# A change to a kernel

A Trainium2 kernel in raw Bass. Each change is traced through the code before it is run; then its result is given, and at the end why.

## The inputs

From the reference program:

~~~python
D_MODEL = 1024
BATCH = 1
SEQ = 512
DEPTH = 1
GRID_W = 64
CTX_LEN = 256
FF_HALF = 2816
F_GROUPS = 4
F_GROUP_DIM = 128
F_WIDTH = F_GROUPS * F_GROUP_DIM
M_HEADS = 4
M_HEAD_DIM = 256
M_WIDTH = M_HEADS * M_HEAD_DIM
CONV_K = 3
CHUNK = 128
N_ADA = 9
EPS = 1e-6
COL_F = 0
COL_Q = COL_F + F_WIDTH
COL_K = COL_Q + M_WIDTH
COL_V = COL_K + M_WIDTH
COL_O = COL_V + M_WIDTH
COL_GATES = COL_O + M_WIDTH
COL_BR = COL_GATES + 4 * M_HEADS
IN_WIDTH = COL_BR + 2 * D_MODEL
DN_HEADS = 8
DN_HEAD_DIM = 128
DN_DIM = DN_HEADS * DN_HEAD_DIM
DN_CHUNK = 64
CONV_WIDTH = 4
SGU_GROUPS = 8
SGU_GROUP_DIM = 128
SGU_DIM = SGU_GROUPS * SGU_GROUP_DIM
SGU_CHUNK = 128
N_GROUPS = 4
EXPERTS_PER_GROUP = 4
N_EXPERTS = N_GROUPS * EXPERTS_PER_GROUP
TOP_K_IN_GROUP = 2
EXPERT_FF = 256
DEEPNORM_ALPHA = (2.0 * DEPTH) ** 0.25
DEEPNORM_BETA = (8.0 * DEPTH) ** -0.25
LN_EPS = 1e-5
NORM_EPS = 1e-6
PROJ_SIZES = (3 * DN_DIM, DN_DIM, DN_HEADS, DN_HEADS, 2 * SGU_DIM, D_MODEL, D_MODEL)
def setup_inputs(seed=0):
    out = dict(first_inputs(seed))
    for name, value in second_inputs(seed + 1).items():
        if name != "x":
            out[name + "_2"] = value
    return out
def setup_inputs(seed=0):
    import zlib
    import numpy as np
    out = dict(_drawn_inputs(seed))
    spreads = {}
    factors = {'conv_b': 36.957,
     'head_g': 2.782,
     'sgu_ln_g_2': 5.486,
     'sgu_ln_b_2': 30.532,
     'router_group_b_2': 6.702,
     'router_expert_b_2': 29.398,
     'ln2_b_2': 2.851,
     'dn_norm_g_2': 2.803,
     'spatial_b_2': 2.76}
    for name, (base, spread) in spreads.items():
        noise = np.random.default_rng([zlib.crc32(name.encode()), seed]).standard_normal(out[name].shape)
        drawn = base * np.exp(spread * noise) if base else spread * noise
        out[name] = __import__('jax').numpy.asarray(drawn.astype(out[name].dtype))
    for name, factor in factors.items():
        out[name] = (out[name] * factor).astype(out[name].dtype)
    return out
~~~

## The kernel

This version passes the check below. Parts that the changes do not touch are left out, as marked.

~~~python
import numpy as np
import concourse.bass as bass
from concourse import mybir
F32 = mybir.dt.float32
F32R = mybir.dt.float32r
ALU = mybir.AluOpType
ACT = mybir.ActivationFunctionType
ds = bass.ds
P = 128
D = 1024
KT = D // P
T = 512
TC = 256
W = T + TC
FFH = 2816
HTILES = FFH // P // 2
ADA = 9
MH = 4
DH = 256
# ... lines 20 to 24 left out
EPS = 1e-6
LN_EPS = 1e-5
# ... lines 27 to 31 left out
RING_RAW, RING_W = 6, 6
ALPHA = 2.0 ** 0.25
# ... lines 34 to 39 left out
TMP = CONST + 4608
MAIN = TMP + 5 * W * 4 + 1024
# ... lines 42 to 46 left out
PARAM_AT = {}
_at = 0
for _n, _s in PARAM_SIZES:
    PARAM_AT[_n] = _at
# ... lines 51 to 58 left out
START = {}
# ... lines 60 to 66 left out
class Stage:
    def __init__(self, e, name):
        self.e, self.nc, self.name, self.used = e, e.nc, name, []
    def sem(self, name):
        s = self.nc.alloc_semaphore(f"{self.name}_{name}")
        self.used.append(s)
        return s
    def sb(self, name, shape, offset, dt=F32):
        size = int(np.prod(shape[1:])) * 4
        assert offset + size <= LIMIT, (self.name, name, offset + size - LIMIT)
        return self.nc.alloc_sbuf_tensor_at(f"{self.name}_{name}", shape, dt, offset=offset)
    def close(self):
        for s in self.used:
            self.nc.gpsimd.sem_clear(s)
        for s in self.e.cleared:
            self.nc.release_semaphore(s)
        self.e.cleared = self.used
def slots(eng, a, b, body, straight=False):
    at = 0
    for name, n, _ in STREAM:
# ... lines 87 to 103 left out
    sp, e.loaded_upto = (e.loaded_upto, min(upto + 2, NSLOTS)), max(e.loaded_upto, min(upto + 2, NSLOTS))
# ... lines 105 to 114 left out
def feed_pool(e, pool, span):
# ... lines 116 to 144 left out
        at = (n * kt + k) * P
# ... lines 146 to 157 left out
        bank = e.bank[2 * p + t // 2] if t < NCH else e.bank[4 + p]
# ... lines 159 to 166 left out
def parts_of(w):
    return [(slice(0, T), 0)] + ([(slice(T, W), 1)] if w == W else [])
NSTRIP = 4
SLOT = 2 * P
EARLY = 9
PER_STEP = 3
class Conditioning:
    def __init__(self, e):
        self.e, self.st = e, Stage(e, "cond")
        self.SC = self.st.sb("sc", [P, KT, 32], MAIN + 141312)
        self.PS = self.st.sb("ps", [P, 2], MAIN + 142336)
        self.ring = [self.st.sb(f"ring{r}", [P, KT * SLOT], MAIN + r * 8192) for r in range(PER_STEP)]
        self.part = [self.st.sb(f"part{r}", [P, SLOT], TMP + 4 * W * 4 + r * SLOT * 4) for r in range(4)]
        self.landed = [self.st.sem(f"landed{r}") for r in range(PER_STEP)]
        self.used, self.parted, self.turned, self.mixed, self.chain = (
            self.st.sem(n) for n in ("used", "parted", "turned", "mixed", "chain"))
        self.steps = (ADA * D // SLOT - EARLY) // PER_STEP
        assert EARLY + PER_STEP * self.steps == ADA * D // SLOT
    def product(self, out, w):
        for k in range(KT):
            q = 32 * (k % NSTRIP)
            last = self.e.nc.tensor.matmul(out[q:q + 32, :], self.SC[:, k, :], w[:, k * SLOT:(k + 1) * SLOT],
                                           start=k < NSTRIP, stop=k >= KT - NSTRIP)
        return last
    def turn(self, out, part):
        for t in range(2):
            last = self.e.nc.tensor.matmul(out[:, 2 * t:2 * t + 2], part[:, t * P:(t + 1) * P], self.PS[:, :],
                                           start=True, stop=True)
        return last
    def shift(self, n0, n, src):
        at = PARAM_AT["b_ada"] + 2 * n0
        return self.e.nc.vector.tensor_tensor(
            self.e.mods[:, 2 * n0:2 * (n0 + n), :], src.rearrange("p (m s) -> p m s", s=2),
            self.e.params[:, at:at + 2 * n].unsqueeze(2).to_broadcast([P, 2 * n, 2]), ALU.add)
    def gains(self, before, after):
        e, V = self.e, self.e.nc.vector
# ... lines 203 to 212 left out
    def out(self, r):
        return self.e.bank[6 + r // 2][:, (r % 2) * SLOT:(r % 2 + 1) * SLOT]
    def sp(self, sp, i):
        for r in range(PER_STEP):
            if i > 1:
                sp.wait_ge(self.used, PER_STEP * (i - 2) + r + 1)
            sp.dma_start(self.ring[r][:, :], self.e.dram["w_ada"][EARLY + PER_STEP * (i - 1) + r]
                         ).then_inc(self.landed[r], 16)
    def pe(self, pe, i):
        if i > 1:
            pe.wait_ge(self.parted, PER_STEP * (i - 1))
            for r in range(PER_STEP):
                n = PER_STEP * (i - 2) + r
                last = self.turn(self.e.bank[7][:, SLOT + 4 * r:SLOT + 4 * r + 4], self.part[n % 4])
            last.then_inc(self.turned, 1)
        if i <= self.steps:
            for r in range(PER_STEP):
                pe.wait_ge(self.landed[r], 16 * i)
                if i > 1 and r == PER_STEP - 1:
                    pe.wait_ge(self.mixed, i - 1)
                self.product(self.out(r), self.ring[r]).then_inc(self.used, 1)
    def act(self, act, i):
        if i <= self.steps:
            for r in range(PER_STEP):
                n = PER_STEP * (i - 1) + r
                act.wait_ge(self.used, PER_STEP * i)
                if n >= 4:
                    act.wait_ge(self.turned, (n - 4) // PER_STEP + 1)
                self.e.nc.scalar.activation(self.part[n % 4][:, :], self.out(r), ACT.Copy).then_inc(self.parted, 1)
    def dve(self, dve, i):
        if i > 1:
            dve.wait_ge(self.turned, i - 1)
            self.shift(EARLY + PER_STEP * (i - 2), PER_STEP, self.e.bank[7][:, SLOT:SLOT + 4 * PER_STEP]
                       ).then_inc(self.mixed, 1)
# ... lines 247 to 355 stand in the diff
        if squares:
            self.sq = [st.sb(f"run_sq{r}", [P, w], TMP + r * W * 4) for r in range(2)]
            self.squared = st.sem("run_squared")
        self.acc = st.sb("run_acc", [P, w], TMP + 4 * W * 4)
        self.summed = st.sem("run_summed")
    def dve_start(self, dve):
        self.e.nc.vector.memset(self.acc[:, :], 0.0).then_inc(self.summed, 1)
    def act(self, act, y, i, p, g):
        if self.squares:
            act.wait_ge(self.e.acc_free, g + 1)
            self.e.nc.scalar.activation(self.sq[p][:, :], y, ACT.Square).then_inc(self.squared, 1)
    def dve(self, dve, y, i, p, g):
        if self.squares:
            dve.wait_ge(self.squared, i + 1)
        else:
            dve.wait_ge(self.e.acc_free, g + 1)
        dve.wait_ge(self.summed, i + 1)
        self.e.nc.vector.tensor_tensor(self.acc[:, :], self.acc[:, :], self.sq[p][:, :] if self.squares else y, ALU.add
                                       ).then_inc(self.summed, 1)
class NormFront:
    def __init__(self, e, name, w, y, uh, ul, acc=None, post=None, pre=None, rstd=None, store=None):
        self.e, self.st, self.w, self.y, self.uh, self.ul = e, Stage(e, name), w, y, uh, ul
        self.acc, self.post, self.pre, self.store = acc, post, pre, store
        self.t = [self.st.sb(f"t{r}", [P, w], TMP + r * W * 4) for r in range(2)]
        self.sq = [self.st.sb(f"sq{r}", [P, w], TMP + (2 + r) * W * 4) for r in range(2)]
        self.ring = self.t + self.sq
        self.r = rstd if rstd is not None else self.st.sb("r", [P, w], TMP + 4 * W * 4)
        self.mean_ready, self.std_ready, self.rstd_ready, self.scaled, self.added, self.squared, self.sq_summed, \
            self.normed, self.hi_ready, self.lo_ready, self.stored = (self.st.sem(n) for n in (
                "mean_ready", "std_ready", "rstd_ready", "scaled", "added", "squared", "sq_summed", "normed",
                "hi_ready", "lo_ready", "stored"))
    def sp(self, sp):
        if self.store is not None:
            sp.wait_ge(self.added, KT)
            sp.dma_start(self.store, self.y[:, :, 0:T]).then_inc(self.stored, 16)
            sp.wait_ge(self.stored, 16)
    def pe(self, pe):
# ... lines 393 to 398 left out
        last.then_inc(self.mean_ready, 1)
        if self.pre is not None:
            pe.wait_ge(self.std_ready, 1)
            for k in range(KT):
                pe.wait_ge(self.squared, k + 1)
# ... lines 404 to 407 left out
    def act(self, act):
        nc, e = self.e.nc, self.e
        def root():
            for c, s in parts_of(self.w):
                last = nc.scalar.activation(self.r[:, c], e.bank[6 + s][:, 0:c.stop - c.start], ACT.Sqrt,
                                            bias=e.eps[:, 0:1])
# ... lines 414 to 428 left out
        if self.pre is not None:
            for k in range(KT):
                act.wait_ge(self.normed, k + 1)
                for c, s in parts_of(self.w):
                    last = nc.scalar.activation(self.uh[:, k, c], self.ring[k % 4][:, c], ACT.Identity,
                                                bias=e.mods[:, 3 * self.pre * KT + k, s:s + 1])
                last.then_inc(self.hi_ready, 1)
    def dve(self, dve):
        nc, e, y, t = self.e.nc, self.e, self.y, self.t
        def scale(k, gain, j, done, t):
# ... lines 439 to 446 left out
        if self.post is not None:
# ... lines 448 to 450 left out
            for k in range(KT):
# ... lines 452 to 455 left out
                dve.wait_ge(self.scaled, k + 1)
# ... lines 457 to 463 left out
        if self.pre is not None:
            ring = self.ring
            scale(0, e.gs, self.pre, self.normed, ring)
            for k in range(KT):
                if k + 1 < KT:
                    scale(k + 1, e.gs, self.pre, self.normed, ring)
                dve.wait_ge(self.hi_ready, k + 1)
# ... lines 471 to 474 left out
                last.then_inc(self.lo_ready, 1)
    def lo_of_out(self, dve, k):
        dve.wait_ge(self.hi_ready, k + 1)
        self.e.nc.vector.tensor_tensor(self.ul[:, k, :], self.y[:, k, :], self.uh[:, k, :].bitcast(F32), ALU.subtract
                                       ).then_inc(self.lo_ready, 1)
def tile_at(t, i):
    return t[:, i, :] if isinstance(i, int) else t[:, ds(i, 1), :].rearrange("p a w -> p (a w)")
def ffn(e, name, up, down, w, htiles, uh, ul, y, hid_at, front=None, late_load=None, cond=None):
    st = Stage(e, name)
# ... lines 484 to 488 left out
    silu_ready, hi_ready, lo_ready, loaded = (st.sem(n) for n in ("silu_ready", "hi_ready", "lo_ready", "loaded"))
# ... lines 490 to 493 left out
    with nc.Block() as block:
        @block.sync
        def _(sp):
            if front is not None:
                front.sp(sp)
            fed = sp_span[0]
            if cond is not None:
                for i in range(1, cond.steps + 1):
                    feed_sp(e, sp, (fed, fed + 1))
                    if i == 1:
                        sp.wait_ge(front.normed, KT)
                    fed += 1
                    cond.sp(sp, i)
            feed_sp(e, sp, (fed, sp_span[1]))
            if late_load is not None:
                sp.wait_ge(e.slot_done, START[f"{up}1"][1])
                sp.dma_start(late_load[0][:, :, :], late_load[1]).then_inc(loaded, 16)
                sp.wait_ge(loaded, 16)
        @block.gpsimd
        def _(pool):
            feed_pool(e, pool, pool_span)
        @block.tensor
        def _(pe):
            if front is not None:
                front.pe(pe)
            for half in range(2):
                def up_slot(nm, i, p, g, ih, gh, ready=None):
                    pe_slot_begin(e, pe, g)
                    pe_feature_major(e, p, KT, 2, uh, ul, ctx, ready=ready).then_inc(e.slot_done, 1)
                g0, g1 = START[f"{up}{half}"]
                if front is not None and half == 0:
                    slots(pe, g0, g0 + 1, lambda *s: up_slot(*s, ready=lambda k: pe.wait_ge(front.lo_ready, k + 1)))
                    if cond is not None:
                        for g in range(g0 + 1, g1):
                            slots(pe, g, g + 1, up_slot)
                            if g - g0 <= cond.steps + 1:
                                cond.pe(pe, g - g0)
                    else:
                        slots(pe, g0 + 1, g1, up_slot)
                else:
                    slots(pe, g0, g1, up_slot)
# ... lines 535 to 538 left out
                slots(pe, d0, d0 + 1, lambda *s: down_slot(*s, ready=lambda k: pe.wait_ge(lo_ready, htiles * half + k + 1)))
                slots(pe, d0 + 1, d1, down_slot)
        @block.scalar
        def _(act):
            if front is not None:
                front.act(act)
            for half in range(2):
                def silu_slot(nm, i, p, g, ih, gh):
# ... lines 547 to 554 left out
                    nc.scalar.activation(tile_at(hh, i), v[p][:, :], ACT.Copy).then_inc(hi_ready, 1)
# ... lines 556 to 613 left out
class Product:
    def __init__(self, seg, pe_body, act_body=None, dve_body=None, ready=None, act_start=None, dve_start=None,
                 sp_start=None, sp_end=None, stages=(), straight=False):
        self.straight = straight
        self.seg, self.pe_body, self.act_body, self.dve_body, self.ready = seg, pe_body, act_body, dve_body, ready
        self.act_start, self.dve_start, self.sp_start, self.sp_end, self.stages = (
            act_start, dve_start, sp_start, sp_end, stages)
# ... lines 621 to 655 left out
        def _(sp):
            products_sp(e, sp, runs, sp_span)
            for r in runs:
                if r.sp_end is not None:
                    r.sp_end(sp)
        @block.gpsimd
        def _(pool):
            feed_pool(e, pool, pool_span)
        @block.tensor
        def _(pe):
            products_pe(e, pe, runs)
        @block.scalar
        def _(act):
            products_act(e, act, runs)
        @block.vector
        def _(dve):
            products_dve(e, dve, runs)
    for r in runs:
        for st in r.stages:
            st.close()
def project_1(e, uh, ul, K, Q, V, XF, bias_tok, front, rows):
    st = Stage(e, "proj")
    nc = e.nc
    raw = [st.sb(f"raw{n}", [P, W], TMP + n * W * 4) for n in range(2)]
# ... lines 680 to 682 left out
    GR = rows.GR
# ... lines 684 to 688 left out
    with nc.Block() as block:
        @block.sync
        def _(sp):
            front.sp(sp)
            sp.wait_ge(front.lo_ready, KT)
            sp.dma_start(bias_tok[:, :], e.dram["bias_tok"]).then_inc(bias_in, 16)
            sp.dma_start(e.dram["uh_s"], uh[:, :, 0:T].bitcast(F32)).then_inc(spilled, 16)
            sp.dma_start(e.dram["ul_s"], ul[:, :, 0:T].bitcast(F32)).then_inc(spilled, 16)
            feed_sp(e, sp, sp_span)
            sp.wait_ge(spilled, 32)
        @block.gpsimd
        def _(pool):
            feed_pool(e, pool, pool_span)
        @block.tensor
        def _(pe):
# ... lines 704 to 718 left out
            x0, x1 = START["wxf"]
# ... lines 720 to 723 left out
        def _(act):
# ... lines 725 to 730 left out
            nc.scalar.activation(GR[:, T:W], e.bank[4 + g0 % 2][:, 0:TC], ACT.Identity,
                                 bias=e.params[:, at:at + 1]).then_inc(e.acc_free, 1)
            def features(dst, w, bias_at, conv_at, m0):
                def body(nm, i, p, g, ih, gh):
                    act.wait_ge(e.slot_done, g + 1)
                    for n in range(2):
                        last = nc.scalar.activation(raw[n][:, 0:T], e.bank[2 * p + n][:, :], ACT.Identity,
                                                    bias=column(bias_at, i, n))
# ... lines 739 to 756 left out
        def _(dve):
# ... lines 758 to 802 left out
            x0, x1 = START["wxf"]
# ... lines 804 to 816 left out
class Fourier:
    def __init__(self, e, XF, yh, yl, at, c_at, uh, ul):
        self.e, self.st, self.XF, self.yh, self.yl, self.uh, self.ul = e, Stage(e, "four"), XF, yh, yl, uh, ul
        sb = self.st.sb
# ... lines 821 to 823 left out
        self.const_in, self.ab_psum, self.ab_ready, self.y_psum, self.y_ready, self.hi_ready, self.lo_ready, self.u_in = (
            self.st.sem(n) for n in ("const_in", "ab_psum", "ab_ready", "y_psum", "y_ready", "hi_ready", "lo_ready",
                                     "u_in"))
# ... lines 827 to 857 left out
    def act(self, act):
        nc, e = self.e.nc, self.e
        for n in range(8):
            act.wait_ge(self.ab_psum, n + 1)
            nc.scalar.activation(self.AB[:, n // 4, n % 4, :], e.bank[n % 2][:, :], ACT.Copy).then_inc(self.ab_ready, 1)
        for gc in range(4):
            act.wait_ge(self.y_ready, gc + 1)
            nc.scalar.activation(self.yh[:, gc, :], self.y[gc % 2][:, :], ACT.Copy).then_inc(self.hi_ready, 1)
    def dve(self, dve):
        nc, e = self.e.nc, self.e
        for gc in range(4):
            dve.wait_ge(self.y_psum, gc + 1)
            nc.vector.tensor_copy(self.y[gc % 2][:, :], e.bank[2 + gc % 2][:, :]).then_inc(self.y_ready, 1)
            dve.wait_ge(self.hi_ready, gc + 1)
            nc.vector.tensor_tensor(self.yl[:, gc, :], self.y[gc % 2][:, :], self.yh[:, gc, :].bitcast(F32), ALU.subtract
                                    ).then_inc(self.lo_ready, 1)
STEPS = [[(T + P * j, None) for j in range(NCC)] + [(P * j, j) for j in range(NCH)],
         [(T + P * j, None) for j in reversed(range(NCC))] + [(P * j, j) for j in reversed(range(NCH))]]
class ScanRows:
    def __init__(self, e, GR, LF, B, RM, ZERO, MP, GC, AE):
        self.e, self.st = e, Stage(e, "rows")
        self.GR, self.LF, self.B, self.RM, self.ZERO, self.MP, self.GC, self.AE = GR, LF, B, RM, ZERO, MP, GC, AE
        self.pre_ready, self.abs_ready, self.exp_ready, self.ln_ready, self.rows_ready, self.col_psum, self.col_ready, \
            self.chain = (self.st.sem(n) for n in ("pre_ready", "abs_ready", "exp_ready", "ln_ready", "rows_ready",
                                                   "col_psum", "col_ready", "chain"))
        self.linked = 0
        self.cut = [[(slice(32 * d, 32 * d + MH), slice(c, c + P)) for c, _ in STEPS[d]] for d in range(2)]
# ... lines 885 to 903 left out
    def dve_sums(self, dve):
        nc, R, link = self.e.nc, 36, self.link
        GR, LF, B, RM, ZERO = self.GR, self.LF, self.B, self.RM, self.ZERO
# ... lines 907 to 917 left out
    def dve_step(self, dve, j):
        nc, link, walk = self.e.nc, self.link, self.walk
        GR, LF, B, RM, MP = self.GR, self.LF, self.B, self.RM, self.MP
# ... lines 921 to 931 left out
    def dve_rows(self, dve):
        B, RM = self.B, self.RM
        self.e.nc.vector.scalar_tensor_tensor(B[:, :], B[:, :], -1.0, RM[:, :], ALU.mult, ALU.subtract
                                              ).then_inc(self.rows_ready, 1)
    def pe(self, pe):
        e, R, n = self.e, 36, NCH + NCC
        pe.wait_ge(self.rows_ready, 1)
        for m, (rows, bank, at) in enumerate(((self.LF, 6, 0), (self.B, 6, n * R), (self.GR, 7, 0))):
            for c in range(n):
                last = e.nc.tensor.matmul(e.bank[bank][:, at + c * R:at + (c + 1) * R], rows[0:R, c * P:(c + 1) * P],
                                          e.ident[0:R, 0:R], start=True, stop=True)
        last.then_inc(self.col_psum, 1)
# ... lines 944 to 951 left out
def scan(e, Q, K, V, C, S, HT, RM, LF, GC, AE, DEC, SEL, MASK, tnum_at, four):
    st = Stage(e, "scan")
    nc = e.nc
    NV = DH + 1
    R, NC = 36, NCH + NCC
# ... lines 957 to 969 left out
    sel_in, zeroed, dec_psum, dec_ready, turned, kept, bc_done, w1_done, wm_done, sw_done, kw_done, num_done, inter_done, aged, upd_done,         c_done, t_done, rd_done, h_first, h_scaled, h_again, chain = (
# ... lines 971 to 984 left out
    with nc.Block() as block:
# ... lines 986 to 997 left out
        def _(pe):
            def turn(n):
# ... lines 1000 to 1069 left out
        def _(act):
            def keep(n):
# ... lines 1072 to 1074 left out
                nc.scalar.activation(out, e.bank[2 + n % 4][:, :].rearrange("p (m c) -> p m c", c=P), ACT.Copy,
                                     scale=DH ** -0.5).then_inc(kept, 1)
            def weigh(g):
# ... lines 1078 to 1084 left out
                if upd[g]:
# ... lines 1086 to 1089 left out
                    for h in range(MH):
                        last = nc.scalar.activation(KW[g % 2][:, h, :].rearrange("p (t c) -> p t c", c=P),
                                                    K[:, 2 * h:2 * h + 2, c:c + P], ACT.Copy,
                                                    scale=WM[:, h, end:end + 1])
# ... lines 1094 to 1105 left out
            def settle(g):
# ... lines 1107 to 1109 left out
                for h in range(MH):
                    last = nc.scalar.activation(HT[:, ch, h * DH:(h + 1) * DH], TN[r][:, h, 0:DH], ACT.Copy,
                                                scale=RD[r][:, 1, h:h + 1])
# ... lines 1113 to 1149 left out
        def _(dve):
# ... lines 1151 to 1155 left out
            def shift(g):
# ... lines 1157 to 1222 left out
class TurnGate:
    def __init__(self, e, name, x, heads, rstd, gain, gate, oh, ol, factor=None):
        self.e, self.st, self.heads, self.wide, self.factor = e, Stage(e, name), heads, D // heads, factor
        self.x, self.rstd, self.gain, self.gate, self.oh, self.ol = x, rstd, gain, gate, oh, ol
# ... lines 1227 to 1230 left out
        self.chain, self.ms_ready, self.sd_ready, self.scaled, self.turned, self.v_ready, self.hi_ready, self.lo_ready = (
            self.st.sem(n) for n in ("chain", "ms_ready", "sd_ready", "scaled", "turned", "v_ready", "hi_ready",
                                     "lo_ready"))
# ... lines 1234 to 1280 left out
    def act(self, act, i):
        for n in range(2):
            act.wait_ge(self.v_ready, 2 * i + n + 1)
            self.e.nc.scalar.activation(tile2(self.oh, i, n), self.v[n][:, :], ACT.Copy).then_inc(self.hi_ready, 1)
# ... lines 1285 to 1300 left out
def product_act(e, seg, xh, xl, out, func, bias=None, norm=None, norm_ready=None, **more):
    def pe_body(pe, p, i, ready):
        return pe_feature_major(e, p, KT, 2, xh, xl, False, between=norm and (lambda: norm.pe(pe, i)), ready=ready)
# ... lines 1304 to 1331 left out
def product_gate_split(e, seg, xh, xl, gate, other, yh, yl, ready=None, pe_last=None, act_last=None):
    st = Stage(e, seg + "_s")
# ... lines 1334 to 1336 left out
    v_ready, hi_ready, lo_ready = (st.sem(n) for n in ("v_ready", "hi_ready", "lo_ready"))
# ... lines 1338 to 1363 left out
        return pe_feature_major(e, p, KT, 2, xh, xl, False, ready=ready)
# ... lines 1365 to 1368 left out
    st = Stage(e, seg)
# ... lines 1370 to 1400 left out
        self.e, self.st, self.GR, self.R, self.SEL, self.COL, self.GL = e, Stage(e, "drows"), GR, R, SEL, COL, GL
# ... lines 1402 to 1409 left out
    def sp(self, sp):
        sp.dma_start(self.SEL[:, :], self.e.dram["sel8"]).then_inc(self.sel_in, 16)
# ... lines 1412 to 1474 left out
    st = Stage(e, "proj2")
# ... lines 1476 to 1480 left out
    con_done, tap_done, silu_done, spilled, turned, kept, squared, r2_done, rr_done, chain = (
        st.sem(n) for n in ("con_done", "tap_done", "silu_done", "spilled", "turned", "kept", "squared", "r2_done",
                            "rr_done", "chain"))
# ... lines 1484 to 1678 left out
            def turn(c, m, x):
                wait(pe, "p_ready", step(c, m + 1, x) + 1)
                for n in range(4):
                    last = nc.tensor.transpose(head(e.bank[x], n), head(XT[c % 2][x], n), e.ident[:, :])
                last.then_inc(s["t_psum"], 1)
# ... lines 1684 to 1817 left out
            def turn(c, m, x):
                wait(act, "t_psum", tstep(c, m, x) + 1)
                wait(act, "xy_psum", step(c, m, x) + 1)
                nc.scalar.activation(X[c % 2][x][:, :], e.bank[x][:, :], ACT.Copy).then_inc(s["x_ready"], 1)
# ... lines 1822 to 2008 left out
    st = Stage(e, "sguv")
# ... lines 2010 to 2014 left out
    ln_in, gelu_done, var_ready, std_ready, chain = (st.sem(n) for n in ("ln_in", "gelu_done", "var_ready", "std_ready",
                                                                        "chain"))
# ... lines 2017 to 2021 left out
        def _(sp):
            sp.dma_start(LNP[:, :], e.dram["sgu_ln"]).then_inc(ln_in, 16)
            feed_sp(e, sp, sp_span)
            sp.wait_ge(ln_in, 16)
        @block.gpsimd
        def _(pool):
            feed_pool(e, pool, pool_span)
        @block.tensor
        def _(pe):
            def body(nm, i, p, g, ih, gh):
                pe_slot_begin(e, pe, g)
                pe_token_major(e, p, 256, xh, xl, False).then_inc(e.slot_done, 1)
            def u_body(nm, i, p, g, ih, gh):
                pe_slot_begin(e, pe, g)
                pe_feature_major(e, p, KT, 2, xh, xl, False).then_inc(e.slot_done, 1)
            slots(pe, a, b, body)
            slots(pe, *u_slots, u_body)
# ... lines 2039 to 2081 left out
    def __init__(self, e, VT, UG, WS, SB, gh, gl):
        self.e, self.st = e, Stage(e, "spat")
        self.VT, self.UG, self.WS, self.SB, self.gh, self.gl = VT, UG, WS, SB, gh, gl
        self.wm = self.st.sb("wm", [P, D // P, P], TMP)
        self.msk = self.st.sb("msk", [P, P], TMP + 4096)
        self.t = [self.st.sb(f"t{r}", [P, T], TMP + 4608 + r * T * 4) for r in range(2)]
        self.v = [self.st.sb(f"v{r}", [P, T], TMP + 4608 + (2 + r) * T * 4) for r in range(2)]
        self.ws_in, self.w_ready, self.mixed, self.t_ready, self.v_ready, self.hi_ready, self.lo_ready = (
            self.st.sem(n) for n in ("ws_in", "w_ready", "mixed", "t_ready", "v_ready", "hi_ready", "lo_ready"))
    def sp(self, sp):
        for t, n in ((self.WS, "spatial_w"), (self.SB, "spatial_b")):
            sp.dma_start(t[:, :, :], self.e.dram[n]).then_inc(self.ws_in, 16)
        sp.dma_start(self.msk[:, :], self.e.dram["causal"]).then_inc(self.ws_in, 16)
# ... lines 2095 to 2112 left out
    def act(self, act, i):
        for n in range(2):
            act.wait_ge(self.v_ready, 2 * i + n + 1)
            self.e.nc.scalar.activation(self.gh[:, 2 * i + n, :], self.v[n][:, :], ACT.Copy
                                        ).then_inc(self.hi_ready, 1)
# ... lines 2118 to 2136 left out
class OutRows:
    def __init__(self, e, yh, yl, X, XR, LN1, at):
        self.e, self.st, self.yh, self.yl, self.ready = e, Stage(e, "late"), yh, yl, None
        self.X, self.XR, self.LN1 = X, XR, LN1
        self.a, self.b = START["w_out2"]
        sb = self.st.sb
        self.hi, self.lo = (sb(n, [P, 2, T], TMP + 8192 + m * 4096, F32R) for m, n in enumerate(("xth", "xtl")))
        self.W, self.GW, self.BW = (sb(n, [P, KT, 32], at + m * 1024) for m, n in enumerate(("rw", "gw", "bw")))
# ... lines 2145 to 2156 left out
        at = PARAM_AT["ln1_g"] + 2 * i + n
# ... lines 2158 to 2176 left out
    def act_residual(self, act, n):
        t, half = n // 2, n % 2
        act.wait_ge(self.res_turned, n + 1)
        self.e.nc.scalar.activation(self.X[:, t, half * 512:(half + 1) * 512], self.e.bank[4 + n % 4][:, :], ACT.Copy,
                                    scale=ALPHA).then_inc(self.res_rows, 1)
# ... lines 2182 to 2187 left out
    def pe(self, pe):
        nc, e = self.e.nc, self.e
        def product(p, t, k):
            out = e.bank[2 * p + t // 2][:, (t % 2) * 256:(t % 2 + 1) * 256]
            col, tok = slice(k * 256, (k + 1) * 256), slice(t * P, (t + 1) * P)
            nc.tensor.matmul(out, self.yh[:, k, tok], e.whi[p][:, col], start=k == 0, stop=False)
            nc.tensor.matmul(out, self.yh[:, k, tok], e.wlo[p][:, col], start=False, stop=False)
            return nc.tensor.matmul(out, self.yl[:, k, tok], e.whi[p][:, col], start=False, stop=k == KT - 1)
        def turn(i):
# ... lines 2197 to 2335 left out
class Grouping:
    def __init__(self, e, late, tok, dest, gsel):
        self.e, self.st, self.late = e, Stage(e, "route"), late
# ... lines 2339 to 2361 left out
    def sp(self, sp):
        d = self.e.dram
        sp.dma_start(self.PRI[:, :], d["priority"]).then_inc(self.const_in, 16)
        sp.dma_start(self.BASE0[:, :], d["group_base"]).then_inc(self.const_in, 16)
        sp.dma_start(self.TRI[:, :], d["before"]).then_inc(self.const_in, 16)
        sp.dma_start(self.tok[:, :, D:REC], d["rec_tail"]).then_inc(self.const_in, 16)
# ... lines 2368 to 2396 left out
        V = nc.vector
# ... lines 2398 to 2466 left out
        V, done = self.e.nc.vector, [0]
# ... lines 2468 to 2477 left out
def moe(e, lead, late):
    nc = e.nc
    st = Stage(e, "moe")
# ... lines 2481 to 2483 left out
    raw = [st.sb(f"raw{r}", [P, 2048], MAIN + 32768 + r * 8192) for r in range(RING_RAW)]
# ... lines 2485 to 2501 left out
    landed = [st.sem(f"landed{r}") for r in range(RING_RAW)]
# ... lines 2503 to 2515 left out
    def lo_ready(eng, s):
        eng.wait_ge(lo_done, s + 1)
    sp_span, pool_span = feed_ahead(e, late.b)
    with nc.Block() as block:
# ... lines 2520 to 2635 left out
        def _(act):
# ... lines 2637 to 2651 left out
            def silu(x):
# ... lines 2653 to 2807 left out
def layout_inputs(i):
    g = {n: np.asarray(v) for n, v in i.items()}
    dram = {}
# ... lines 2811 to 2818 left out
    params = {
# ... lines 2820 to 2853 left out
        dram[n] = layout_stream(m, KT, 2)
# ... lines 2855 to 2902 left out
def setup(nc, dram):
    e = Env()
    e.nc, e.dram, e.cleared = nc, dram, []
    e.split_upto, e.loaded_upto = 2, 2
    at = lambda n, shape, off, dt=F32: nc.alloc_sbuf_tensor_at(n, shape, dt, offset=off)
    e.raw = [at(f"raw{p}", [P, 2048], RAW + p * 8192) for p in range(2)]
    e.whi = [at(f"whi{p}", [P, 2048], WHI + p * 8192, F32R) for p in range(2)]
    e.wlo = [at(f"wlo{p}", [P, 2048], WLO + p * 8192, F32R) for p in range(2)]
    off = [CONST]
    def resident(n, shape):
        t = at(n, shape, off[0])
        off[0] += (int(np.prod(shape[1:])) * 4 + 31) // 32 * 32
        assert off[0] <= TMP, (n, off[0] - TMP)
        return t
    e.params, e.mods = resident("params", [P, NPARAM]), resident("mods", [P, ADA * KT, 2])
    e.gs, e.gg = resident("gs", [P, 3, KT, 2]), resident("gg", [P, 3, KT, 2])
    e.ident, e.ones, e.mean_ones = (resident(n, [P, P]) for n in ("ident", "ones", "mean_ones"))
    e.one_col, e.eps = resident("one_col", [P, 1]), resident("eps", [P, 2])
    e.bank = [nc.alloc_psum_tensor(f"bank{b}", [P, 512], F32) for b in range(8)]
    e.w_landed = [nc.alloc_semaphore(f"w_landed{p}") for p in range(2)]
    e.w_hi, e.w_split, e.slot_done, e.acc_free = (
        nc.alloc_semaphore(n) for n in ("w_hi", "w_split", "slot_done", "acc_free"))
# ... lines 2925 to 2934 stand in the diff
              cond=e.cond)
    at = lambda n, shape, off, dt=F32: nc.alloc_sbuf_tensor_at(n, shape, dt, offset=MAIN + off)
    uh, ul = at("uh_m", [P, KT, W], 24576, F32R), at("ul_m", [P, KT, W], 49152, F32R)
    n2 = NormFront(e, "n2", W, y, uh, ul, acc=acc, post=(0, xr), pre=1, store=dram["h1"])
    K, V, Q = at("K", [P, KT, W], 74752), at("V", [P, NCH + NCC, D + MH], 99328), at("Q", [P, KT, T], 124032)
    XF, bias_tok, GR = at("XF", [P, NCH, 512], 0), at("bias_tok", [P, D + 512], 8192), at("GR", [P, W], 14336)
    B, LF = at("B", [36, W], 20480), nc.alloc_sbuf_tensor_at("LF", [36, W], F32, offset=TMP + 4 * W * 4)
    RM, ZERO = at("RM", [36, W], 17408), nc.alloc_sbuf_tensor_at("ZERO", [36, P], F32, offset=TMP + 5 * W * 4)
    GC, DEC, MP = at("GC", [P, (NCH + NCC) * 36], 140416), at("DEC", [P, 2, 24], 141280), at("MP", [36, 8], 141504)
    AE = at("AE", [P, 2 * (NCH + NCC) * 36], 11264)
    rows = ScanRows(e, GR, LF, B, RM, ZERO, MP, GC, AE)
    project_1(e, uh, ul, K, Q, V, XF, bias_tok, n2, rows)
    SEL, MASK = at("SEL", [36, MH * P], 8192), at("MASK", [P, 2 * P], 10240)
    C = [at(f"C{n}", [P, 2, DH + 1], 24576 + n * 2080) for n in range(2 * MH)]
    S, HT = at("S", [P, NCH, MH, P], 41216), at("HT", [P, NCH, D], 58368)
    uh, ul = at("uh_r", [P, KT, T], 24576, F32R), at("ul_r", [P, KT, T], 40960, F32R)
    yfh, yfl = at("yfh", [P, 4, T], 107520, F32R), at("yfl", [P, 4, T], 115712, F32R)
    four = Fourier(e, XF, yfh, yfl, MAIN + 74752, MAIN + 20480, uh, ul)
    scan(e, Q, K, V, C, S, HT, RM, LF, GC, AE, DEC, SEL, MASK, MAIN + 49408, four)
# ... lines 2954 to 2958 left out
    norm = TurnGate(e, "hn", HT, MH, RS, lambda i, n: column_of(e, PARAM_AT["head_g"], i, n), O, mh, ml)
    mixed, mixed_ready = product_gate_split(e, "w_mproj", mh, ml, GM, GF, yh, yl,
                                            ready=lambda pe, k: pe.wait_ge(norm.lo_ready, k + 1))
    out, acc = product_out(e, "w_out", yh, yl, Y1, XR, dram["h1"], START["w_four"][1], True, mixed_ready)
    products(e, [product_act(e, "wo", uh, ul, O, ACT.Sigmoid, "bo", act_start=norm.act_norm, dve_start=norm.dve_norm),
                 product_act(e, "wgf", uh, ul, GF, ACT.Sigmoid, "bgf", norm=norm, norm_ready=START["wo"][1],
                             straight=True),
                 product_act(e, "wgm", uh, ul, GM, ACT.Sigmoid, "bgm"),
                 product_gate(e, "w_four", 4, yfh, yfl, GF), mixed, out])
    uh, ul = at("uh_b", [P, KT, T], 0, F32R), at("ul_b", [P, KT, T], 16384, F32R)
    n3 = NormFront(e, "n3", T, Y1, uh, ul, acc=acc, post=(1, XR), pre=2)
    Y2 = at("Y2", [P, KT, T], 107520)
    acc = ffn(e, "fb", "gu_b", "dn_b", T, HTILES, uh, ul, Y2, MAIN + 32768, front=n3)
# ... lines 2972 to 2974 left out
    VT, KT_ = at("VTD", [P, NCH, DNH, P], 65536), at("KTD", [P, NCH, DNH, P], 81920)
# ... lines 2976 to 2978 left out
    COL, GL = at("COL", [P, NCH, 4, DNH], 125952), at("GL", [P, DNH, NCH], 126464)
# ... lines 2980 to 2989 left out
    back_in = [back.sem(f"in{k}") for k in range(4)]
    def reload(sp):
        for k in range(4):
            kk = slice(2 * k, 2 * k + 2)
# ... lines 2994 to 3006 left out
    VT, LNP = at("VT", [P, NCH, D], 114688), at("LNP", [P, 2 * D], 65536)
    UG = at("UG", [P, KT, T], 32768)
    sgu_project(e, xh, xl, VT, LNP, UG)
    WS, SB = at("WS", [P, D // P, P], 73728), at("SB", [P, D // P, P], 77824)
# ... lines 3011 to 3026 left out
    dram = {n[:-5]: nc.dram_tensor(n, a.shape, F32, kind="ExternalInput").ap() for n, a in arrays.items()}
    for n, shape in INTERNAL:
        dram[n] = nc.dram_tensor(f"{n}_scratch", shape, F32, kind="Internal").ap()
# ... lines 3030 to 3033 left out
~~~

## The check

Each version is built for the chip and then run in the instruction-level simulator with its race detector on. The run must end, and the outputs must be finite and agree with the reference within bounds. A version can fail by a data race, a semaphore race, a deadlock, NaN or inf, wrong values, a read of memory that it has not written, or a refusal by the build. The simulator fills memory that was never written with NaN and refuses most reads of bytes that still belong to an earlier tile. The race detector takes semaphore waits and drains, with what follows from them, as order. Queue order serves between TensorE's matmuls and transposes, except in the row-tile case below; on another engine it does not order a compute instruction's write after an earlier compute instruction's read, whatever the distance. It also counts as data races, when nothing orders them, two engines on one PSUM bank and 32-partition quadrant, reads included; two matmuls from different row tiles of one tiling mode into one bank and quadrant; and two Pool instructions in which different Q7 cores both read or both write the same 16 partitions, the cores being counted from each operand's start partition. A wait on an engine's compute instruction covers its earlier compute instructions. Most reads of SBUF or PSUM bytes last written under another tensor's name are refused, padding included.

## Change 1, to the kernel above

~~~diff
--- before.py
+++ after.py
@@ -247,109 +247,142 @@
         if i > self.steps:
             dve.wait_ge(self.mixed, self.steps)
             self.gains((1, 2), (0, 1, 2)).then_inc(self.chain, 1)
-def prologue(e):
-    st = Stage(e, "ada")
-    nc = e.nc
-    e.cond = cond = Conditioning(e)
-    ring = [st.sb(f"w{r}", [P, KT * SLOT], MAIN + 24576 + r * 8192) for r in range(EARLY)]
-    part = [st.sb(f"part{r}", [P, SLOT], MAIN + 98304 + r * SLOT * 4) for r in range(EARLY)]
-    x = st.sb("x", [P, KT, W], MAIN)
-    landed = [st.sem(f"landed{r}") for r in range(EARLY)]
-    params_in, x_in, used, parted, turned, silu, ones_set, consts_set, chain = (
-        st.sem(n) for n in ("params_in", "x_in", "used", "parted", "turned", "silu", "ones_set", "consts_set", "chain"))
-    out = [e.bank[r // 2][:, (r % 2) * SLOT:(r % 2 + 1) * SLOT] for r in range(EARLY)]
-    e.x0 = x
-    e.rstd0, act_stats, dve_stats, pe_stats = rms_stats(e, st, W, x)
-    with nc.Block() as block:
-        @block.sync
-        def _(sp):
-            sp.dma_start(e.params[:, :], e.dram["params"]).then_inc(params_in, 16)
-            sp.dma_start(e.ident[:, :], e.dram["ident"]).then_inc(params_in, 16)
-            sp.dma_start(cond.PS[:, :], e.dram["strip_sel"]).then_inc(params_in, 16)
-            sp.dma_start(x[:, :, :], e.dram["x"]).then_inc(x_in, 16)
-            for r in range(EARLY):
-                sp.dma_start(ring[r][:, :], e.dram["w_ada"][r]).then_inc(landed[r], 16)
-            for g in range(2):
-                sp.dma_start(e.raw[g][:, :], e.dram["gu_a0"][g]).then_inc(e.w_landed[g], 16)
-            sp.wait_ge(params_in, 48)
-        @block.gpsimd
-        def _(pool):
-            pool.wait_ge(ones_set, 1)
-            feed_pool(e, pool, (0, 2))
-        @block.scalar
-        def _(act):
-            act.wait_ge(params_in, 48)
-            act.wait_ge(consts_set, 1)
-            for s, n in enumerate(("c", "c_ctx")):
-                at = PARAM_AT[n]
-                nc.scalar.activation(cond.SC[:, :, s], e.params[:, at:at + KT], ACT.Silu).then_inc(silu, 1)
-            act.wait_ge(x_in, 16)
-            act_stats(act)
-            for r in range(EARLY):
-                act.wait_ge(used, min(r | 1, EARLY - 1) + 1)
-                nc.scalar.activation(part[r][:, :], out[r], ACT.Copy).then_inc(parted, 1)
-        @block.tensor
-        def _(pe):
-            pe.wait_ge(silu, 2)
-            pe.wait_ge(params_in, 48)
-            for r in range(EARLY):
-                if r == EARLY // 2:
-                    pe_stats(pe)
-                pe.wait_ge(landed[r], 16)
-                cond.product(out[r], ring[r]).then_inc(used, 1)
-            for r in range(EARLY):
-                pe.wait_ge(parted, r + 1)
-                last = cond.turn(e.bank[5][:, 4 * r:4 * r + 4], part[r])
-            last.then_inc(turned, 1)
-        @block.vector
-        def _(dve):
-            nc.vector.memset(e.one_col[:, :], 1.0).then_inc(ones_set, 1)
-            nc.vector.memset(e.eps[:, 0:1], EPS)
-            nc.vector.memset(e.eps[:, 1:2], LN_EPS)
-            nc.vector.memset(e.mean_ones[:, :], 1.0 / D)
-            nc.vector.memset(cond.SC[:, :, :], 0.0)
-            nc.vector.memset(e.ones[:, :], 1.0).then_inc(consts_set, 1)
-            dve_stats(dve)
-            dve.wait_ge(turned, 1)
-            cond.shift(0, EARLY, e.bank[5][:, 0:4 * EARLY]).then_inc(chain, 1)
-            dve.wait_ge(chain, 1)
-            cond.gains((0,), ())
-    st.close()
-def rms_stats(e, st, w, x):
-    nc = e.nc
-    sq = [st.sb(f"sq{r}", [P, w], TMP + r * W * 4) for r in range(2)]
-    acc = st.sb("acc", [P, w], TMP + 2 * W * 4)
-    rstd = st.sb("rstd", [P, w], TMP + 4 * W * 4)
-    squared, summed, mean_ready, std_ready, rstd_ready = (
-        st.sem(n) for n in ("squared", "summed", "mean_ready", "std_ready", "rstd_ready"))
-    def act_part(act):
+class FirstNorm:
+    def __init__(self, e, uh, ul):
+        self.e, self.uh, self.ul = e, uh, ul
+        e.cond = Conditioning(e)
+        self.st = st = Stage(e, "n1")
+        self.ada = [st.sb(f"ada{r}", [P, KT * SLOT], MAIN + 24576 + r * 8192) for r in range(EARLY)]
+        self.part = [st.sb(f"part{r}", [P, SLOT], MAIN + 98304 + r * SLOT * 4) for r in range(EARLY)]
+        self.x = st.sb("x", [P, KT, W], MAIN)
+        self.sq = [st.sb(f"sq{r}", [P, W], TMP + r * W * 4) for r in range(2)]
+        self.acc, self.rstd = st.sb("acc", [P, W], TMP + 2 * W * 4), st.sb("rstd", [P, W], TMP + 4 * W * 4)
+        self.t = [st.sb(f"t{r}", [P, W], TMP + r * W * 4) for r in range(4)]
+        self.landed = [st.sem(f"landed{r}") for r in range(EARLY)]
+        self.x_in = [st.sem(f"x_in{h}") for h in range(2)]
+        (self.params_in, self.used, self.parted, self.turned, self.silu, self.consts_set, self.chain, self.squared,
+         self.summed, self.mean_ready, self.std_ready, self.rstd_ready, self.scaled, self.gains_set, self.normed,
+         self.hi_ready, self.lo_ready) = (st.sem(n) for n in (
+             "params_in", "used", "parted", "turned", "silu", "consts_set", "chain", "squared", "summed", "mean_ready",
+             "std_ready", "rstd_ready", "scaled", "gains_set", "normed", "hi_ready", "lo_ready"))
+        self.out = [e.bank[r // 2][:, (r % 2) * SLOT:(r % 2 + 1) * SLOT] for r in range(EARLY)]
+        assert EARLY * SLOT == (2 * KT + 2) * P
+    def sp(self, sp):
+        e = self.e
+        sp.dma_start(e.params[:, :], e.dram["params"]).then_inc(self.params_in, 16)
+        sp.dma_start(e.ident[:, :], e.dram["ident"]).then_inc(self.params_in, 16)
+        sp.dma_start(e.cond.PS[:, :], e.dram["strip_sel"]).then_inc(self.params_in, 16)
+        for h in range(2):
+            kk = slice(h * KT // 2, (h + 1) * KT // 2)
+            sp.dma_start(self.x[:, kk, :], e.dram["x"][:, kk, :]).then_inc(self.x_in[h], 16)
+        for r in range(EARLY):
+            if r == EARLY - 1:
+                sp.dma_start(e.raw[0][:, :], e.dram["gu_a0"][0]).then_inc(e.w_landed[0], 16)
+            sp.dma_start(self.ada[r][:, :], e.dram["w_ada"][r]).then_inc(self.landed[r], 16)
+        sp.dma_start(e.raw[1][:, :], e.dram["gu_a0"][1]).then_inc(e.w_landed[1], 16)
+    def pe(self, pe):
+        nc, e = self.e.nc, self.e
+        def turn(out, r0, r1):
+            pe.wait_ge(self.parted, r1)
+            for r in range(r0, r1):
+                last = e.cond.turn(out[:, 4 * (r - r0):4 * (r - r0) + 4], self.part[r])
+            return last
+        pe.wait_ge(self.silu, 2)
+        pe.wait_ge(self.params_in, 48)
+        for r in range(EARLY):
+            pe.wait_ge(self.landed[r], 16)
+            e.cond.product(self.out[r], self.ada[r]).then_inc(self.used, 1)
+            if r == 0:
+                pe.wait_ge(self.summed, KT)
+                for c, s in parts_of(W):
+                    last = nc.tensor.matmul(e.bank[6 + s][:, 0:c.stop - c.start], e.mean_ones[:, :], self.acc[:, c],
+                                            start=True, stop=True)
+                last.then_inc(self.mean_ready, 1)
+            if r in (3, 5, 7):
+                turn(e.bank[5][:, 4 * (r - 3):4 * (r - 1)], r - 3, r - 1)
+            if r == 7:
+                turn(e.bank[5][:, 24:32], 6, 8).then_inc(self.turned, 1)
+        turn(e.bank[7][:, 0:4], 8, 9).then_inc(self.turned, 1)
+    def act(self, act):
+        nc, e = self.e.nc, self.e
+        def parts(r0, r1):
+            act.wait_ge(self.used, r1)
+            for r in range(r0, r1):
+                nc.scalar.activation(self.part[r][:, :], self.out[r], ACT.Copy).then_inc(self.parted, 1)
+        def high(p):
+            act.wait_ge(e.w_landed[p], 16)
+            nc.scalar.activation(e.whi[p][:, :], e.raw[p][:, :], ACT.Copy).then_inc(e.w_hi, 1)
+        act.wait_ge(self.params_in, 48)
+        act.wait_ge(self.consts_set, 1)
+        for s, n in enumerate(("c", "c_ctx")):
+            at = PARAM_AT[n]
+            nc.scalar.activation(e.cond.SC[:, :, s], e.params[:, at:at + KT], ACT.Silu).then_inc(self.silu, 1)
         for k in range(KT):
+            act.wait_ge(self.x_in[2 * k // KT], 16)
             if k >= 2:
-                act.wait_ge(summed, k - 1)
-            nc.scalar.activation(sq[k % 2][:, :], x[:, k, :], ACT.Square).then_inc(squared, 1)
-        act.wait_ge(mean_ready, 1)
-        for c, s in parts_of(w):
-            last = nc.scalar.activation(acc[:, c], e.bank[6 + s][:, 0:c.stop - c.start], ACT.Sqrt,
+                act.wait_ge(self.summed, k - 1)
+            nc.scalar.activation(self.sq[k % 2][:, :], self.x[:, k, :], ACT.Square).then_inc(self.squared, 1)
+        act.wait_ge(self.mean_ready, 1)
+        for c, s in parts_of(W):
+            last = nc.scalar.activation(self.acc[:, c], e.bank[6 + s][:, 0:c.stop - c.start], ACT.Sqrt,
                                         bias=e.eps[:, 0:1])
-        last.then_inc(std_ready, 1)
-    def dve_part(dve):
+        last.then_inc(self.std_ready, 1)
+        for r in range(0, 8, 2):
+            parts(r, r + 2)
+        high(0)
+        act.wait_ge(self.gains_set, 1)
         for k in range(KT):
-            dve.wait_ge(squared, k + 1)
+            act.wait_ge(self.scaled, k + 1)
+            if k >= 4:
+                act.wait_ge(self.lo_ready, k - 3)
+            for c, s in parts_of(W):
+                last = nc.scalar.activation(self.t[k % 4][:, c], self.x[:, k, c], ACT.Identity,
+                                            scale=e.gs[:, 0, k, s:s + 1], bias=e.mods[:, k, s:s + 1])
+            last.then_inc(self.normed, 1)
+            act.wait_ge(self.normed, k + 1)
+            nc.scalar.activation(self.uh[:, k, :], self.t[k % 4][:, :], ACT.Copy).then_inc(self.hi_ready, 1)
             if k == 0:
-                nc.vector.tensor_copy(acc[:, :], sq[0][:, :]).then_inc(summed, 1)
+                parts(8, 9)
+        high(1)
+    def dve(self, dve):
+        nc, e = self.e.nc, self.e
+        V = nc.vector
+        def low(p):
+            dve.wait_ge(e.w_hi, p + 1)
+            V.tensor_tensor(e.wlo[p][:, :], e.raw[p][:, :], e.whi[p][:, :].bitcast(F32), ALU.subtract
+                            ).then_inc(e.w_split, 1)
+        V.memset(e.one_col[:, :], 1.0)
+        V.memset(e.eps[:, 0:1], EPS)
+        V.memset(e.eps[:, 1:2], LN_EPS)
+        V.memset(e.mean_ones[:, :], 1.0 / D)
+        V.memset(e.cond.SC[:, :, :], 0.0)
+        V.memset(e.ones[:, :], 1.0).then_inc(self.consts_set, 1)
+        for k in range(KT):
+            dve.wait_ge(self.squared, k + 1)
+            if k == 0:
+                V.tensor_copy(self.acc[:, :], self.sq[0][:, :]).then_inc(self.summed, 1)
             else:
-                dve.wait_ge(summed, k)
-                nc.vector.tensor_tensor(acc[:, :], acc[:, :], sq[k % 2][:, :], ALU.add).then_inc(summed, 1)
-        dve.wait_ge(std_ready, 1)
-        nc.vector.reciprocal(rstd[:, :], acc[:, :]).then_inc(rstd_ready, 1)
-        dve.wait_ge(rstd_ready, 1)
-    def pe_part(pe):
-        pe.wait_ge(summed, KT)
-        for c, s in parts_of(w):
-            last = nc.tensor.matmul(e.bank[6 + s][:, 0:c.stop - c.start], e.mean_ones[:, :], acc[:, c],
-                                    start=True, stop=True)
-        last.then_inc(mean_ready, 1)
-    return rstd, act_part, dve_part, pe_part
+                dve.wait_ge(self.summed, k)
+                V.tensor_tensor(self.acc[:, :], self.acc[:, :], self.sq[k % 2][:, :], ALU.add).then_inc(self.summed, 1)
+        dve.wait_ge(self.std_ready, 1)
+        V.reciprocal(self.rstd[:, :], self.acc[:, :]).then_inc(self.rstd_ready, 1)
+        dve.wait_ge(self.rstd_ready, 1)
+        for k in range(KT):
+            V.tensor_tensor(self.x[:, k, :], self.x[:, k, :], self.rstd[:, :], ALU.mult).then_inc(self.scaled, 1)
+        dve.wait_ge(self.turned, 1)
+        e.cond.shift(0, 8, e.bank[5][:, 0:32]).then_inc(self.chain, 1)
+        dve.wait_ge(self.chain, 1)
+        e.cond.gains((0,), ()).then_inc(self.gains_set, 1)
+        low(0)
+        for k in range(KT):
+            dve.wait_ge(self.hi_ready, k + 1)
+            V.tensor_tensor(self.ul[:, k, :], self.t[k % 4][:, :], self.uh[:, k, :].bitcast(F32), ALU.subtract
+                            ).then_inc(self.lo_ready, 1)
+            if k == 2:
+                dve.wait_ge(self.turned, 2)
+                e.cond.shift(8, 1, e.bank[7][:, 0:4]).then_inc(self.chain, 1)
+                dve.wait_ge(self.chain, 2)
+        low(1)
 class RunningSum:
     def __init__(self, e, st, w, squares):
         self.e, self.squares = e, squares
@@ -2925,10 +2958,9 @@
     return e
 def program(nc, dram):
     e = setup(nc, dram)
-    prologue(e)
     uh = nc.alloc_sbuf_tensor_at("uh_a", [P, KT, W], F32R, offset=MAIN + 24576)
     ul = nc.alloc_sbuf_tensor_at("ul_a", [P, KT, W], F32R, offset=MAIN + 49152)
-    n1 = NormFront(e, "n1", W, e.x0, uh, ul, pre=0, rstd=e.rstd0)
+    n1 = FirstNorm(e, uh, ul)
     y = nc.alloc_sbuf_tensor_at("y_a", [P, KT, W], F32, offset=MAIN)
     xr = nc.alloc_sbuf_tensor_at("xr", [P, KT, W], F32, offset=MAIN + 24576)
     acc = ffn(e, "fa", "gu_a", "dn_a", W, HTILES, uh, ul, y, MAIN + 73728, front=n1, late_load=(xr, dram["x"]),
~~~

### Trace

1. Hunks, in order.
- `prologue` and `rms_stats` go: their block, Pool's `wait_ge(ones_set, 1)` and `feed_pool(e, pool, (0, 2))`, and NormFront for n1.
- `FirstNorm` holds their work: DMAs of params, x halves, nine `ada` tiles and raw[0..1]; banks 0-4 for products, 5 and 7 for turns, 6 and 7 for the mean; tiles `sq`, `acc`, `t`, `rstd` in TMP.
- `high(p)` on ScalarE and `low(p)` on VectorE split slots 0 and 1, incrementing `e.w_hi` and `e.w_split`.
- `program` passes `FirstNorm` as `front` to `ffn`.

2. Can the start deadlock? DVE memsets reach `consts_set`; ScalarE makes SC, `silu`=2; PE does product 0, then waits `summed` 8. Squares need only `x_in`, and for k>=2 `summed` k-1. DVE supplies 1 to 8. The mean leads to the roots, then `parts(0,2)` waits `used` 2, which product 1 gives. At r=3 PE waits `parted` 2; at r=5, 4; at r=7, 6 and then 8, with `parts(6,8)` needing only `used` 8. `turned`=1, DVE sets `gains_set`, ScalarE goes on. `parts(8,9)` at k=0 needs product 8, which follows the turns. `turned`=2 feeds DVE at k=2. At k=4 ScalarE waits `lo_ready` 1. No cycle.

3. Are the columns right? Turns of r=0..7 land at bank 5 columns 0:8, 8:16, 16:24, 24:32; `shift(0, 8, ...)` reads 0:32 and makes mods 0..15. The scan of k uses bias `mods[:, k]`, shift rows 0..7, and `gs` from `gains((0,), ())`. Tile 8 gives mods 16 and 17 through `bank[7][:, 0:4]`. The body of `gains` is left out; its use elsewhere with `.then_inc` shows that it returns an instruction.

4. PSUM conflicts? ScalarE reads bank r//2 only after both products of the pair (`used` r+2), and later products use other banks. Bank 5 gets no write after `turned` 1 until slot 1, whose weights need DVE's later work. Bank 7: the roots read it before `parted` 9 on the same engine, and PE waits `parted` 9 before the turn. DVE's bank 7 read comes before `lo_ready` 8, for which PE waits in slot 0, before any `cond.pe`. Banks 0, 1 and 4 for slot 0 are covered by `parted` 9. All close.

5. SBUF reuse. t0 and t1 lie on `sq`, t2 on `acc`; ScalarE writes them after `gains_set`, which covers DVE's reads, and PE's read of `acc` is covered by `mean_ready`. For k=4, `lo_ready` 1 says DVE has read t0, and `hi_ready` before it covers ScalarE's own read. uh covers ada 0..2, ul covers ada 3..5; `used` 8 and `turned` 1 precede those writes. `cond.ring` lies on x (MAIN to +24576); sp waits `front.normed` KT, and the last reads of x are those activations. `cond.part` lies on `rstd`, whose reads end at `scaled` 8, which ScalarE awaited. Hid tiles cover ada 6..8 and `part` and are written after slot 0. These close.

6. First uses. `mean_ones`, `eps` and SC are before `consts_set`, and PE reaches them through `silu`. DVE reads params after `turned`, and PE had waited `params_in` 48. Pool lost `ones_set`: does it read `one_col` too early? Its first slot is now 2, and raw[0] may be refilled only after `low(0)`, which follows the memset on DVE. The waits in `feed_sp` are left out, but a later refill without such a wait would have raced in the passing code. Closed.

7. Operands: `ACT.Copy` into F32R `whi`, and a VectorE subtract through `bitcast(F32)` into F32R `wlo`; both forms stand elsewhere (`uh`, `ul`), all in SBUF. Legal.

8. The shared semaphores. Who increments `w_hi` and `w_split`? Before, Pool's `feed_pool` fed both from slot 0 on, one queue. Now ScalarE gives `w_hi` 1 and 2, DVE gives `w_split` 1 and 2, and Pool goes on with slot 2 in the same block, with no barrier between. Can Pool's slot 2 increment come before `high(1)` or `low(1)`?
- Slot 2 needs raw[0] refilled, which needs `w_split` 1, given by `low(0)` before the DVE loop.
- It needs whi[0] free, that is `slot_done` 1. Slot 0's matmuls wait `front.lo_ready, k + 1` up to 8 and the split of slot 0. `lo_ready` 8 needs `hi_ready` 8.
- `high(1)` is issued after the eighth `hi_ready` instruction and itself waits `w_landed[1]` 16; `low(1)` comes after the eighth `lo_ready`. Neither is before `slot_done` 1 by any printed wait.

9. Consequence by number. After `high(0)`, `w_hi`=1. If Pool's slot 2 copy ends before `high(1)`, `w_hi`=2 and DVE's `dve.wait_ge(e.w_hi, p + 1)` with p=1 passes, so `low(1)` would read a `whi[1]` not yet written. Likewise the third `w_split` increment (Pool) is unordered with `low(1)`, so PE's wait for slot 1 at `w_split` 2 could be met by Pool's. In ordinary timing `high(1)` is about 2 µs and Pool's copy after slot 0 is slower, so values would likely come right. Order by duration is no order: the Trainium skill, on its architecture page, says engines run in parallel and synchronise only through semaphores.

10. Might `feed_pool` contain a wait that closes this? Its lines are left out. For its former use Pool was sole producer, so a wait on `w_split` g before slot g was not needed; a wait on its own `w_hi` comes after its increment. The printed lines give no edge from `high(1)` or `low(1)` to Pool's slot 2.

11. Weighing. The schedule, banks, aliasing and coefficients hold. The one open fault is the pair of counters now incremented by three engines with waits that a different engine's increment can meet. It is on every schedule a missing order, though rarely a wrong number, so the forecast is a semaphore race, at `w_hi` 2 or `w_split` 2. The doubt is an unseen wait in `feed_pool`.

Verdict before the run: it fails with a semaphore race (chance of passing: 36 in 100).

### Result

The version failed with a semaphore race.

~~~text
SemaphoreRace: Pool (I-313) increments semaphore 102:w_hi from 2 to 3 and is not ordered after DVE (I-3259)'s wait for it >= 2, which can be met by Activation (I-2968) (incremented it to 2) and also by this update: on hardware the wait may pass after either.
~~~

## Trying a fix

Steps 8 and 9 found this: DVE (I-3259) is `low(1)` waiting for `w_hi` 2, Activation (I-2968) is `high(1)`, and Pool (I-313) gives the unordered increment. Pool must start after `low(1)`, whose `w_split` 2 covers both counters, in the block of `ffn` that receives `cond`.

~~~diff
--- before.py
+++ after.py
@@ -545,4 +545,6 @@
         @block.gpsimd
         def _(pool):
+            if cond is not None:
+                pool.wait_ge(e.w_split, 2)
             feed_pool(e, pool, pool_span)
         @block.tensor
~~~

Pool's increments of both counters now follow `low(1)`: for `w_hi` they come after the flagged wait, and for `w_split` after the two increments that PE's waits count. `FirstNorm` needs nothing from Pool, so the wait adds no cycle; it also orders `one_col`. The remaining risk is a second fault that the first hid, in the left-out feed lines or in the closing of the front's stage. Chance of passing: 85 in 100.

The patched version passed the check.

The pass confirms that `pool.wait_ge(e.w_split, 2)` closes the reported race and adds no deadlock in the simulator; the patched version was not run on a chip. It cures the fault and leaves `FirstNorm` whole. Pool may no longer begin slot 2 before `low(1)` ends, an overlap that the change had left open. The forecast's words on PE's `w_split` waits rest on the left-out `pe_slot_begin`. No run tested `w_split` alone.

## Why change 1 failed

The deciding rule is the race detector's: an increment that a `wait_ge` did not count, but that could also meet it, must be ordered after that wait, or after the increments it counted. Before the change, `feed_pool(e, pool, (0, 2))` gave the first counts from Pool's own queue, so each counter had one producer as far as the printed lines show; the body of `feed_pool` is left out. The Trainium skill's architecture page says engines run in parallel and synchronise only through semaphores, so a chip could take wrong weights.

The trace in hindsight. The forecast before the run was right, and steps 8 and 9 decided it. Step 8's claims that slot 2 needs raw[0] refilled and `slot_done` 1, and step 10's view of `feed_pool`, rest on left-out lines. The result settles step 10's doubt: no unseen wait supplied the missing order. Pool's first count in the message agrees with step 6's "Its first slot is now 2". Step 9's second fault, on `w_split`, was not reported; the patched version lacks it, since Pool waits for `w_split` 2 before its slots.

To carry over. When the first increments of a running counter move to another engine, check, for each wait on the moved counts, that the old producer's next increment is ordered after that wait or after the increments that the wait counts. Here the repair places it after the consumer's wait, which itself needs `high(1)`'s increment.
